# A change to a kernel

A Trainium2 kernel in raw Bass. Each change is traced through the code before it is run; then its result is given, and at the end why.

## The inputs

From the reference program:

~~~python
D_MODEL = 1024
BATCH = 1
SEQ = 256
DEPTH = 2
N_MIXERS = 2
N_HEADS = 16
HEAD_DIM = D_MODEL // N_HEADS
BLOCK_Q = 128
POOL_WINDOWS = (2, 4, 8, 16)
N_POOL_GROUPS = len(POOL_WINDOWS)
POOL_GROUP = D_MODEL // N_POOL_GROUPS
D_FF = 2816
PLE_DIM = 256
EPS = 1e-6
CHUNK = 64
Q_BLOCK = 128
ROPE_THETA = 10000.0
LN_EPS = 1e-5
RMS_EPS = 1e-6
DN_ALPHA = (2 * DEPTH) ** 0.25
DN_BETA = (8 * DEPTH) ** -0.25
N_MLA = (DEPTH + 1) // 2
N_DSA = DEPTH // 2
MLA_HEADS = 8
MLA_NOPE = 128
MLA_ROPE = 64
MLA_V = 128
MLA_Q_RANK = 384
MLA_KV_RANK = 256
MLA_IN = MLA_Q_RANK + MLA_KV_RANK + MLA_ROPE
DSA_HEADS = 8
DSA_HEAD_DIM = D_MODEL // DSA_HEADS
IDX_HEADS = 8
IDX_DIM = 64
DSA_TOPK_MAX = 256
DSA_HD = DSA_HEADS * DSA_HEAD_DIM
DSA_IN = 3 * DSA_HD + IDX_HEADS * IDX_DIM + IDX_DIM + IDX_HEADS
PEER_HEADS = 8
PEER_NKEYS = 128
PEER_EXPERTS = PEER_NKEYS * PEER_NKEYS
PEER_QDIM = 256
PEER_TOPK = 16
PEER_TOK_BLOCK = 128
_drawn_inputs = setup_inputs
def setup_inputs(seed=0):
    out = dict(first_inputs(seed))
    for name, value in second_inputs(seed + 1).items():
        if name != "x":
            out[name + "_2"] = value
    return out
def setup_inputs(seed=0):
    import zlib
    import numpy as np
    out = dict(_drawn_inputs(seed))
    spreads = {}
    factors = {'q_norm': 3.008,
     'k_norm': 3.19,
     'norm_ple': 3.528,
     'mla_q_norm_2': 8.0,
     'mla_kv_norm_2': 8.0}
    for name, (base, spread) in spreads.items():
        noise = np.random.default_rng([zlib.crc32(name.encode()), seed]).standard_normal(out[name].shape)
        drawn = base * np.exp(spread * noise) if base else spread * noise
        out[name] = __import__('jax').numpy.asarray(drawn.astype(out[name].dtype))
    for name, factor in factors.items():
        out[name] = (out[name] * factor).astype(out[name].dtype)
    return out
~~~

## The kernel

This version passes the check below. Parts that the changes do not touch are left out, as marked.

~~~python
import numpy as np
from contextlib import ExitStack, contextmanager
import concourse.bass as bass
from concourse import mybir
F32 = mybir.dt.float32
F32R = mybir.dt.float32r
U32 = mybir.dt.uint32
ALU = mybir.AluOpType
ACT = mybir.ActivationFunctionType
AX_X = mybir.AxisListType.X
P = 128
D = 1024
T = 256
TB = T // P
HALVES = 2
PARTS = TB * HALVES
KD = D // P
# ... lines 18 to 25 left out
H2 = 8
IDX = 64
KEEP = min(256, T // 4)
NK = 128
K16 = 16
UNIT = 1024
RAW, SPLIT = 6, 4
PAIR = 384
NEG = -1e30
# ... lines 35 to 39 left out
IDENT, IOTA, HALF, ONE, QG, KG, G_MLA = 0, 128, 256, 257, 258, 259, 260
# ... lines 41 to 44 left out
A_Q, A_K, A_V, A_QT, A_KT = 0, 2048, 4096, 6144, 8192
# ... lines 46 to 51 left out
M_C, M_QR, M_ROT, M_QRT, M_KRD, M_KRT, M_RA, M_RB, M_SM, M_PT, M_ROPE = (
    0, 2048, 3072, 10240, 11264, 11520, 12288, 13312, 16384, 19456, 27136)
S_I, S_IROT, S_IT, S_KID, S_KIT, S_RA, S_RB, S_SM, S_PT, S_QROT, S_KROT, S_IDX, S_ROPE, S_RELU, S_W, S_SEL = (
# ... lines 55 to 70 left out
    return plan
SPREAD = 8
PAIRS = 3
# ... lines 74 to 79 stand in the diff
    at = 0
    for part, count in unit_plan():
        if part == name:
# ... lines 83 to 134 left out
class Tally:
    def __init__(self, eng, start=()):
        self.eng, self.at, self.step, self.i = eng, dict(start), {}, None
    def value(self, sem):
        v = self.at.get(sem.name, 0)
        return v if self.i is None else v + self.step.get(sem.name, 0) * self.i
    def after(self, sem, n=1):
        self.at[sem.name] = self.at.get(sem.name, 0) + n
        return self.value(sem)
    skip = after
# ... lines 145 to 156 left out
def program(nc, stream, x_in_dram, consts, stickc, poolc, scalec, ropec, lnc, subkeys, out):
    with ExitStack() as ctx:
# ... lines 159 to 169 left out
        act_hi, act_lo = act_both[:, 0], act_both[:, 1]
# ... lines 171 to 181 left out
        small = sb("small", [P, 96])
# ... lines 183 to 187 left out
        ps = ctx.enter_context(nc.psum_tensor("ps", [P, 8, 512], F32))
# ... lines 189 to 191 left out
        unit_used = sem("unit_used")
# ... lines 193 to 210 left out
        part_done = sem("part_done")
# ... lines 212 to 214 left out
        rows_ready = sem("rows_ready")
        turned = sem("turned")
        turned_hi = sem("turned_hi")
        act_ready = sem("act_ready")
        turned_kept = sem("turned_kept")
        acc_kept = sem("acc_kept")
# ... lines 221 to 233 left out
        o_done = sem("o_done")
        o_hi = sem("o_hi")
# ... lines 236 to 239 left out
        s_used = sem("s_used")
        max_ready = sem("max_ready")
        e_done = sem("e_done")
        p_ready = sem("p_ready")
        p_turned = sem("p_turned")
        p_kept = sem("p_kept")
# ... lines 246 to 274 left out
        ident = cst[:, IDENT:IDENT + P]
        iota = cst[:, IOTA:IOTA + P]
        def area(at, n):
            return arena[:, at:at + n]
        def tok(at, n):
            return area(at, TB * n).rearrange("p (b n) -> p b n", b=TB)
# ... lines 281 to 286 left out
        q_tok, k_tok, v_tok = tok(A_Q, D), tok(A_K, D), tok(A_V, D)
        qT, kT = blk(A_QT, KD), blk(A_KT, KD)
# ... lines 289 to 312 left out
        def query_unit(u):
# ... lines 314 to 316 left out
            if s < RAW + SPLIT:
                return split_room[:, s - RAW, :]
            at = UNIT * (s - RAW - SPLIT)
            return query_room[:, at:at + UNIT]
        near = pad[:, 0:HOT * 4 * NK].rearrange("p (s n) -> p s n", n=NK)
        gate_cells = nc.dram_tensor("gate_cells", [NK * NK * T, 1], F32)
        token = sb("token", [P, TB])
        cell, experts = hot[:, 0, :].bitcast(U32), hot[:, 1, :]
        both_rows = nc.dram_tensor("both_rows", [NK * NK, 2 * D], F32)
# ... lines 326 to 331 stand in the diff
            return PICKS // TB * (n % TB) + K16 * (n // TB)
        def item_units(n):
            u = Q_EARLY + n
# ... lines 335 to 337 left out
        def _(sp):
# ... lines 339 to 343 left out
            def feed(first, end):
                turns = (end - first) // RAW
                if turns:
                    with sp.Fori(0, turns) as i:
                        for u in range(first, first + RAW):
                            sp.wait_ge(unit_used, i * RAW + (u - RAW + 1))
                            sp.dma_start(raw[:, u % RAW, :], stream[i * RAW + source(u)]).then_inc(landed[u % RAW], 16)
                for u in range(first + RAW * turns, end):
                    sp.wait_ge(unit_used, u - RAW + 1)
# ... lines 353 to 361 left out
            for u in range(2 * H2):
                if u < RAW:
                    sp.wait_ge(unit_used, QUERY_1 + u - RAW + 1)
                elif u < QUERY_SLOTS:
                    sp.wait_ge(unit_used, QUERY_1)
                else:
                    sp.wait_ge(unit_used, QUERY_1 + u - QUERY_SLOTS + 1)
# ... lines 369 to 375 left out
        def _(pool):
            t = Tally(pool)
            pool.wait_ge(consts_in, 16)
            def power(src, dst, n, ready=rstd_ready):
                pool.wait_ge(var_ready, t.after(var_ready))
                pool.tensor_tensor(small[:, dst:dst + n], small[:, src:src + n],
                                   cst[:, HALF:HALF + 1].broadcast_to([P, n]), ALU.pow).then_inc(ready, 1)
# ... lines 383 to 387 left out
            def relay(f):
# ... lines 389 to 397 left out
                for n in range(PER_FFN):
                    s = (first + n) % RELAY_OUT
                    pool.wait_ge(relay_turned, first + n + 1)
                    for a in range(4):
                        rows = both_rows[P * (first + n):P * (first + n) + P, T * a:T * a + T]
# ... lines 403 to 425 left out
            def load_gates(copies):
                rows = gate_cells.rearrange("(c i t) o -> c i (t o)", c=NK, i=NK)
# ... lines 428 to 508 left out
        def _(act):
# ... lines 510 to 514 left out
            def split(n=1):
                for _ in range(n):
                    u = units[0]
                    units[0] += 1
                    act.wait_ge(landed[u % RAW], t.after(landed[u % RAW], 16))
                    free = t.after(unit_used)
                    if u >= SPLIT:
                        act.wait_ge(unit_used, free)
                    act.activation(w_hi[:, u % SPLIT, :], raw[:, u % RAW, :], ACT.Copy).then_inc(hi_done, 1)
            def unit_steps(n):
                return [(landed[s], 16 * n // RAW) for s in range(RAW)] + [(unit_used, n)]
            def square(b, h, first=False):
# ... lines 527 to 531 left out
                act.activation(sq[:, b, half(h)], x[:, b, half(h)], ACT.Square,
                               accum_out=small[:, n:n + 1]).then_inc(stat_ready, 1)
# ... lines 534 to 547 left out
            def turned_ln(n):
                for b in range(4):
                    act.wait_ge(turned, t.after(turned))
                    for k in (2 * b, 2 * b + 1):
                        g = G_LN + 2 * KD * n + k
                        ins = act.activation(xT[:, k, :], ps[:, 4 + b, (k % 2) * T:(k % 2) * T + T], ACT.Identity,
                                             scale=cst[:, g:g + 1], bias=cst[:, g + KD:g + KD + 1])
                    step(ins)
                    act.activation(act_hi[:, 2 * b:2 * b + 2, :], xT[:, 2 * b:2 * b + 2, :],
                                   ACT.Copy).then_inc(turned_hi, 1)
            def turned_whole(n, b):
                for bank in range(4):
                    act.wait_ge(turned, t.after(turned))
                    for k in (2 * bank, 2 * bank + 1):
                        g = G_LN + 2 * KD * n + k
                        at = T * (k % 2) + P * b
                        ins = act.activation(query_x[:, k, P * b:P * b + P], ps[:, bank, at:at + P], ACT.Identity,
                                             scale=cst[:, g:g + 1], bias=cst[:, g + KD:g + KD + 1])
                    ins.then_inc(x_turned, 1)
            def keep_turned(dst, banks, gain=1.0):
                for n, b in enumerate(banks):
                    act.wait_ge(turned, t.after(turned))
                    act.activation(dst[:, 512 * n:512 * n + 512], ps[:, b, :], ACT.Copy,
                                   scale=gain).then_inc(turned_kept, 1)
            def product_done():
                act.wait_ge(unit_used, t.value(unit_used))
            def keep_acc(dst, s, n=D, func=ACT.Copy, roots=0):
                product_done()
                if roots:
                    act.wait_ge(scale_ready, TB * roots)
                for b in range(TB):
                    scale = small[:, 16 + b:17 + b] if roots else 1.0
                    ins = act.activation(dst[:, b, :], acc(s, n)[:, b, :], func, scale=scale)
                ins.then_inc(acc_kept, 1)
# ... lines 582 to 584 left out
            def early_norm(g, pending, first=False, at=4):
# ... lines 586 to 600 left out
            def ffn():
                def chunk(s, units_after=1, splits=3, spread_roots=False):
                    act.wait_ge(unit_used, t.value(unit_used) + units_after)
                    act.activation(two(gate_up_low[:, s, :]), ps[:, 4 + 2 * s:6 + 2 * s, T:2 * T],
                                   ACT.Copy).then_inc(low_kept, 1)
                    split()
                    if spread_roots:
                        act.wait_ge(roots_spread, t.after(roots_spread))
                        act.activation(spread, ps[:, 0, 0:T], ACT.Copy).then_inc(roots_kept, 1)
# ... lines 610 to 613 left out
                    act.activation(h_hi[:, s, :], prod[:, s, :], ACT.Copy).then_inc(h_hi_ready, 1)
# ... lines 615 to 620 left out
            def stick_breaking():
# ... lines 622 to 624 left out
                def output_high(p):
                    act.wait_ge(o_done, t.after(o_done))
                    act.activation(act_hi[:, p, :].rearrange("p (b q) -> p b q", b=TB), mixed(p),
                                   ACT.Copy).then_inc(o_hi, 1)
                def softplus(p):
                    act.wait_ge(size_done, p + 1)
                    step(act.activation(sizes(p), sizes(p), ACT.Exp, scale=-1.0))
# ... lines 632 to 639 left out
                for p in range(2, N_PAIRS):
                    weights_of(p)
                    output_high(p - 1)
# ... lines 643 to 652 stand in the diff
                        act.wait_ge(max_ready, t.after(max_ready))
                        for b, (lo, hi) in enumerate(((0, P), (P, PAIR))):
                            ins = act.activation(sm[:, n, lo:hi], sm[:, n, lo:hi], ACT.Exp,
                                                 bias=stats[:, 2 * n + b:2 * n + b + 1],
                                                 accum_out=stats[:, 16 + 2 * n + b:17 + 2 * n + b])
# ... lines 658 to 666 stand in the diff
                    act.activation(sq[:, b, :], x[:, b, :], ACT.Square,
                                   bias=small[:, 12 + b:13 + b],
                                   accum_out=small[:, 4 + b:5 + b]).then_inc(stat_ready, 1)
# ... lines 670 to 674 left out
            def keep_query(u, used, b=0):
                act.wait_ge(unit_used, used + u + 1)
                act.activation(area(E_Q + T * u + P * b, T - P * b), ps[:, 4 + u % 2, P * b:T],
                               ACT.Copy).then_inc(query_kept, 1)
            def keep_scores(h, b=0):
                act.wait_ge(scores_done, t.after(scores_done))
                act.activation(area(E_S + 512 * h + T * b, 512 - T * b), ps[:, 6 + h % 2, T * b:512],
                               ACT.Copy).then_inc(score_kept, 1)
            def first_block():
                for u in range(2):
                    act.wait_ge(first_query_done, u + 1)
                    act.activation(area(E_Q + T * u, P), ps[:, 4 + u, 0:P], ACT.Copy).then_inc(first_query_kept, 1)
                act.wait_ge(first_scores_done, 1)
                act.activation(area(E_S, T), ps[:, 6, 0:T], ACT.Copy).then_inc(first_score_kept, 1)
            def gathered():
                used = QUERY_1
# ... lines 691 to 695 left out
                def diagonals(g):
                    act.wait_ge(weight_ready, g + 1)
                    for p in GROUPS[g]:
                        if p >= DIAG_RING:
                            act.wait_ge(up_used, p - DIAG_RING + 1)
                        act.activation(diags[:, p % DIAG_RING, :], ident, ACT.Copy,
                                       scale=weights[:, p:p + 1]).then_inc(diag_ready, 1)
# ... lines 703 to 729 left out
            for i in range(DEPTH):
# ... lines 731 to 760 left out
                for b in range(TB):
                    act.activation(sigma[:, b, :], acc(0)[:, b, :], ACT.Sigmoid,
                                   scale=small[:, 16 + b:17 + b]).then_inc(sigma_ready, 1)
            t.skip(x_ready, PARTS)
            for i in range(DEPTH):
# ... lines 766 to 770 left out
                if i == 0:
                    c_tok = tok(M_C, 704)
                    split(KD - 1)
                    act.wait_ge(unit_used, t.value(unit_used) + 1)
                    for lo, hi in ((0, Q_RANK), (Q_RANK, 704)):
                        for b in range(TB):
                            ins = act.activation(c_tok[:, b, lo:hi], acc(0, 704)[:, b, lo:hi], ACT.Copy)
                        ins.then_inc(acc_kept, 1)
# ... lines 779 to 785 left out
                    act.wait_ge(acc_kept, KEPT_MLA)
# ... lines 787 to 795 left out
                    ins.then_inc(acc_kept, 1)
# ... lines 797 to 800 left out
                    act.activation(area(M_KRT, T), ps[:, 3, 0:T], ACT.Copy).then_inc(turned_kept, 1)
                    act.preload_act_table_set("exp_and_others")
                    split(3)
                    keep_turned(area(M_QRT, 1024), range(2, 4))
                    product_done()
                    for b in range(4):
                        ins = act.activation(area(A_QT + 512 * b, 512), ps[:, 4 + b, :], ACT.Copy)
                    ins.then_inc(acc_kept, 1)
                    split(2)
                    product_done()
                    for b in range(4):
                        ins = act.activation(area(A_KT + 512 * b, 512), ps[:, b, :], ACT.Copy)
# ... lines 813 to 819 stand in the diff
                        for h in heads:
                            act.wait_ge(i_done, t.after(i_done))
                            if h >= 2:
                                act.wait_ge(relu_used, t.after(relu_used))
                            act.activation(relu[:, h % 2, :], ps[:, 4 + h % 4, 0:PAIR],
                                           ACT.Relu).then_inc(relu_done, 1)
                    split(KD)
                    keep_acc(tok(S_I, 584), 0, 584)
                    split(4)
                    keep_turned(area(S_IT, 1024), range(2))
                    act.wait_ge(turned, t.after(turned))
                    act.activation(area(S_KIT, T), ps[:, 2, 0:T], ACT.Copy).then_inc(turned_kept, 1)
                    split(4)
                    keep_acc(q_tok, 1)
                    split(4)
                    relus(range(4))
                    split(2)
                    relus(range(4, H2))
# ... lines 838 to 850 stand in the diff
                    turned_whole(2 * i, 1)
# ... lines 852 to 858 stand in the diff
                used = t.value(unit_used)
                for u in range(2 * H2):
                    if u == 2:
                        keep_scores(0)
                    keep_query(u, used)
# ... lines 864 to 869 left out
                for c in range(NK):
                    if c >= NK - ITEMS:
                        act.wait_ge(scores_taken, c - (NK - ITEMS) + 1)
                    act.wait_ge(unit_used, t.value(unit_used) + 1)
# ... lines 874 to 881 left out
                def chunk_high(c):
                    act.wait_ge(weighted, c + 1)
                    act.activation(act_hi[:, c % RING, :], keep[:, c, :], ACT.Copy).then_inc(eh_hi, 1)
# ... lines 885 to 893 left out
        def _(dve):
# ... lines 895 to 900 left out
            def split(n=1):
                for _ in range(n):
                    u = units[0]
                    units[0] += 1
                    dve.wait_ge(hi_done, t.after(hi_done))
                    dve.tensor_tensor(w_lo[:, u % RAW, :], raw[:, u % RAW, :],
                                      w_hi[:, u % SPLIT, :].bitcast(F32), ALU.subtract).then_inc(lo_done, 1)
            def product_done(pending=0):
                dve.wait_ge(unit_used, t.at[hi_done.name] + pending - SPLIT)
# ... lines 910 to 959 left out
            def ffn():
# ... lines 961 to 994 left out
                dve.tensor_scalar(small[:, 20:22], small[:, 16:18], 0.5, None, ALU.mult).then_inc(half_roots, 1)
# ... lines 996 to 1005 left out
            def head_norm(rows, scale, eps):
                dve.wait_ge(acc_kept, t.after(acc_kept))
                flat = rows.rearrange("p b n -> p (b n)")
# ... lines 1009 to 1011 left out
                step(dve.tensor_reduce(small[:, 32:64], sqf.rearrange("p (h d) -> p h d", d=HD), AX_X, ALU.add))
                dve.tensor_scalar(small[:, 32:64], small[:, 32:64], scale, eps, ALU.mult,
                                  ALU.add).then_inc(var_ready, 1)
                split(4)
                dve.wait_ge(rstd_ready, t.after(rstd_ready))
                heads = flat.rearrange("p (h d) -> p h d", d=HD)
# ... lines 1018 to 1026 stand in the diff
                ahead = area(A_STICKC, P)
                dve.tensor_scalar(neg_tri, ahead, -1.0, None, ALU.add)
                dve.tensor_scalar(neg_mask, ahead, -1.0, 2.0 ** 99, ALU.add, ALU.mult)
                dve.tensor_scalar(neg_ones, area(A_STICKC + PAIR + P, P), -1.0, None, ALU.mult).then_inc(terms_ready, 1)
                dve.wait_ge(terms_ready, 1)
            def stick_breaking():
# ... lines 1033 to 1043 left out
                def output_low(p):
                    dve.wait_ge(o_hi, t.after(o_hi))
                    dve.tensor_tensor(act_lo[:, p, :].rearrange("p (b q) -> p b q", b=TB), mixed(p),
                                      act_hi[:, p, :].bitcast(F32).rearrange("p (b q) -> p b q", b=TB),
                                      ALU.subtract).then_inc(act_ready, 1)
# ... lines 1049 to 1064 left out
            def rope(dst, src, ra, rb, at, half):
# ... lines 1066 to 1074 left out
                step(dve.tensor_tensor(b2, x1, sin, ALU.mult))
                dve.tensor_tensor(dst[:, :, :, 0:half], a1, b1, ALU.subtract)
                return dve.tensor_tensor(dst[:, :, :, half:2 * half], a2, b2, ALU.add)
# ... lines 1078 to 1095 stand in the diff
                        for b, (lo, hi) in enumerate(parts):
                            ins = dve.tensor_reduce(stats[:, 2 * n + b:2 * n + b + 1], sm[:, n, lo:hi], AX_X,
                                                    ALU.max, negate=True)
                        ins.then_inc(max_ready, 1)
                    if 1 <= n <= H2:
                        m = n - 1
                        dve.wait_ge(e_done, t.after(e_done))
                        step(dve.reciprocal(stats[:, 32 + 2 * (m % 8):34 + 2 * (m % 8)], stats[:, 16 + 2 * m:18 + 2 * m]))
                        for b, (lo, hi) in enumerate(parts):
# ... lines 1105 to 1112 stand in the diff
            def mean(b):
                at = 8 + HALVES * b
                step(dve.tensor_tensor(small[:, at:at + 1], small[:, at:at + 1], small[:, at + 1:at + 2], ALU.add))
                dve.tensor_scalar(small[:, 12 + b:13 + b], small[:, at:at + 1], -1.0 / D, None,
                                  ALU.mult).then_inc(mean_ready, 1)
            def layer_norm(pending=1):
                for n in range(PARTS):
                    b, c = part(n, pending)
# ... lines 1121 to 1124 left out
                for b in range(TB):
                    dve.wait_ge(stat_ready, t.after(stat_ready))
                    inverse_root(b, small[:, 4 + b:5 + b], LN_EPS)
                    for h in range(HALVES):
                        dve.tensor_scalar(x[:, b, half(h)], x[:, b, half(h)], small[:, 12 + b:13 + b],
                                          small[:, 16 + b:17 + b], ALU.add, ALU.mult).then_inc(rows_ready, 1)
            def finish_block(b, loaded, value):
                dve.wait_ge(loaded, value)
# ... lines 1133 to 1175 left out
            for i in range(DEPTH):
# ... lines 1177 to 1183 left out
                if i == 0:
# ... lines 1185 to 1188 left out
                    low_with_gain(1, ps[:, 4, T:2 * T], G_MLA).then_inc(act_ready, 1)
                    dve.wait_ge(turned_hi, t.after(turned_hi))
                    low_with_gain(2, ps[:, 5, 0:T], G_MLA).then_inc(act_ready, 1)
                    dve.wait_ge(acc_kept, t.after(acc_kept, 2))
# ... lines 1193 to 1210 left out
                    ins.then_inc(rows_ready, 1)
                    dve.wait_ge(rstd_ready, t.after(rstd_ready))
                    step(dve.tensor_scalar(small[:, 22:24], small[:, 16:18], (P + ROPE) ** -0.5, None, ALU.mult))
                    split(3)
                    dve.wait_ge(acc_kept, t.after(acc_kept))
                    rope(heads_of(M_ROT, H2, ROPE), heads_of(M_QR, H2, ROPE), heads_of(M_RA, H2, ROPE),
                         heads_of(M_RB, H2, ROPE), tables, 32).then_inc(rows_ready, 1)
                    dve.wait_ge(turned_hi, t.after(turned_hi))
                    low_with_gain(3, ps[:, 2, 0:T], G_MLA)
                    low_with_gain(4, ps[:, 2, T:2 * T], G_MLA).then_inc(act_ready, 1)
                    split(3)
# ... lines 1222 to 1228 stand in the diff
                    dve.wait_ge(rope_in, t.after(rope_in, 16))
                    tables = (S_ROPE, S_ROPE + 64)
                    wide = (S_ROPE + 512, S_ROPE + 640)
                    i_tok = tok(S_I, 584)
                    kid = tok(S_KID, P)
# ... lines 1234 to 1238 left out
                    dve.tensor_copy(kid[:, :, IDX:P], kid[:, :, 0:IDX]).then_inc(rows_ready, 1)
                    split(KD)
                    dve.wait_ge(acc_kept, t.after(acc_kept))
                    rope(heads_of(S_QROT, H2, P), heads_of(A_Q, H2, P), heads_of(S_RA, H2, P),
                         heads_of(S_RB, H2, P), wide, 64).then_inc(rows_ready, 1)
                    relu, score = blk(S_RELU, 2, PAIR), area(S_IDX, PAIR)
                    def index_score(heads):
                        for h in heads:
                            dve.wait_ge(relu_done, t.after(relu_done))
                            for b, (lo, hi) in enumerate(((0, P), (P, PAIR))):
# ... lines 1249 to 1252 left out
                                else:
                                    ins = dve.scalar_tensor_tensor(score[:, lo:hi], r, w, score[:, lo:hi],
# ... lines 1255 to 1262 left out
                    work, sel = area(S_W, PAIR), area(S_SEL, PAIR)
                    step(dve.tensor_tensor(work, score, area(S_ROPE + 128, PAIR), ALU.add))
                    dve.wait_ge(acc_kept, t.after(acc_kept))
# ... lines 1266 to 1286 stand in the diff
                def scratch(n):
                    room = area(E_ROWS + 2 * D * (ROW_RING - 1), 2 * D) if (i, n) == (1, 0) else pad
                    return (room[:, X_P1:X_P1 + T], room[:, X_CA:X_CA + T], room[:, X_CB:X_CB + T],
# ... lines 1290 to 1366 left out
                def half_index(lo):
                    _, _, _, eq, key = scratch(0)
                    some, c = slice(lo, lo + 8), slice(lo, lo + 8)
                    both = lambda a: a.rearrange("p (f k) -> p f k", f=2)
# ... lines 1371 to 1548 left out
        def _(pe):
            t = Tally(pe)
            units = [0]
            def unit():
                pe.wait_ge(lo_done, t.after(lo_done))
                units[0] += 1
                return units[0] - 1
            def mm3(dst, lhs, rhs, first, last, **kw):
                pe.matmul(dst, lhs[0], rhs[0], start=first, stop=False, **kw)
                pe.matmul(dst, lhs[0], rhs[1], start=False, stop=False, **kw)
                return pe.matmul(dst, lhs[1], rhs[0], start=False, stop=last, **kw)
            def w(s, lo, n):
                return w_hi[:, s % SPLIT, lo:lo + n], w_lo[:, s % RAW, lo:lo + n]
            def a(k, lo=0, n=T):
                return act_hi[:, k, lo:lo + n], act_lo[:, k, lo:lo + n]
            def rows(set_, n_units, n=D, fresh=True, at=0, then={}, by_part=False, late=()):
                for k in range(n_units):
                    if (fresh and k % 2 == 0) or k in late:
                        pe.wait_ge(act_ready, t.after(act_ready))
                    s = unit()
                    for b in range(TB):
                        lhs = a(at + k, P * b, P)
                        for lo in range(0, n, 512):
                            m = min(512, n - lo)
                            ins = mm3(ps[:, 4 * set_ + 2 * b + lo // 512, 0:m], lhs, w(s, lo, m), k == 0,
                                      k == n_units - 1)
                            if by_part and k == n_units - 1 and (b, lo) != (TB - 1, 512):
                                ins.then_inc(part_done, 1)
                    ins.then_inc(unit_used, 1)
                    if k in then:
                        then[k]()
# ... lines 1580 to 1584 left out
            def turn_rows(src, banks):
                for n, bank in enumerate(banks):
                    turn([src[:, :, P * k:P * k + P] for k in (2 * n, 2 * n + 1)], bank)
# ... lines 1588 to 1658 left out
            def stick_breaking():
                pe.wait_ge(turned_kept, t.after(turned_kept, 4))
                pe.wait_ge(terms_ready, 1)
                def logits(p):
                    if p >= 4:
                        pe.wait_ge(act_ready, t.after(act_ready))
# ... lines 1665 to 1677 left out
                def mix(p):
                    pe.wait_ge(w_exp, p + 1)
                    for h in range(2):
                        e, v = logw[:, 2 * p + h, :], slice(HD * (2 * p + h), HD * (2 * p + h) + HD)
                        o = mixed(p)[64 * h:64 * h + 64]
                        pe.matmul(o[:, 0, :], v_tok[:, 0, v], e[:, 0:P], start=True, stop=True, skip_group_check=True)
                        pe.matmul(o[:, 1, :], v_tok[:, 0, v], e[:, P:T], start=True, stop=False, skip_group_check=True)
                        ins = pe.matmul(o[:, 1, :], v_tok[:, 1, v], e[:, T:PAIR], start=False, stop=True,
                                        skip_group_check=True)
                    ins.then_inc(o_done, 1)
                logits(0)
                logits(1)
                pe.wait_ge(acc_kept, t.after(acc_kept))
# ... lines 1691 to 1694 left out
                mix(0)
                for p in range(2, N_PAIRS):
                    sums(p)
                    if p + 2 < N_PAIRS:
                        logits(p + 2)
# ... lines 1700 to 1744 stand in the diff
                    turn_by_halves(x, loaded=x_in)
                else:
                    late_norm(4 * i, 0)
                ffn()
                late_norm(4 * i + 1)
                if i == 0:
                    def turn_keys():
                        pe.wait_ge(rows_ready, t.after(rows_ready))
                        pe.wait_ge(turned_kept, t.after(turned_kept, 4))
                        turn_rows(k_tok, range(4))
                    rows(0, KD)
                    rows(1, KD, fresh=False)
                    pe.wait_ge(acc_kept, t.after(acc_kept))
                    pe.wait_ge(rows_ready, t.after(rows_ready))
                    turn_rows(q_tok, range(4))
                    pe.wait_ge(acc_kept, t.after(acc_kept))
# ... lines 1761 to 1763 left out
                else:
                    rows(0, KD)
                    pe.wait_ge(acc_kept, t.after(acc_kept))
                    pe.wait_ge(pool_in, t.after(pool_in, 32))
                    mats = area(A_POOLC, 2048).rearrange("p (g b t) -> p g b t", g=4, b=TB)
                    for bank in range(4):
                        for n in range(2):
                            c = slice(P * (2 * bank + n), P * (2 * bank + n) + P)
                            dst = ps[:, 4 + bank, T * n:T * n + T]
# ... lines 1773 to 1776 left out
                    pe.wait_ge(act_ready, t.after(act_ready, 4))
                    s0, s1 = unit(), unit()
                    for b in range(TB):
                        for g in range(4):
                            dst = ps[:, 2 * b + g // 2, T * (g % 2):T * (g % 2) + T]
                            mm3(dst, a(2 * g, P * b, P), w(s0, T * g, T), True, False)
                            ins = mm3(dst, a(2 * g + 1, P * b, P), w(s1, T * g, T), False, True)
                            if g % 2 and (b, g) != (TB - 1, 3):
                                ins.then_inc(part_done, 1)
                    ins.then_inc(unit_used, 2)
# ... lines 1787 to 1793 left out
                for b in range(TB):
                    for h in range(HALVES):
# ... lines 1796 to 1798 left out
                        if (b, h) != (TB - 1, HALVES - 1):
                            ins.then_inc(part_done, 1)
                ins.then_inc(unit_used, 3)
                pe.wait_ge(sigma_ready, t.after(sigma_ready, TB))
            t.skip(x_ready, PARTS * (4 * DEPTH - 1))
            for i in range(DEPTH):
# ... lines 1805 to 1809 left out
                if i == 0:
# ... lines 1811 to 1813 left out
                    pe.wait_ge(acc_kept, t.after(acc_kept))
                    turn(c[0:2], 4)
                    turn(c[2:3], 5)
                    pe.wait_ge(acc_kept, t.after(acc_kept))
                    pe.wait_ge(act_ready, t.after(act_ready, 2))
# ... lines 1819 to 1822 left out
                    ins.then_inc(unit_used, 1)
# ... lines 1824 to 1826 left out
                    ins.then_inc(unit_used, 1)
                    pe.wait_ge(rows_ready, t.after(rows_ready))
                    turn(c[3:5], 2)
                    turn([krd], 3)
                    def head_features(first_bank, depth, at, rope_kept=False):
                        for n in range(H2 * depth):
                            if n % 8 == 0:
                                if n:
                                    ins.then_inc(unit_used, 1)
                                s = unit()
                                if n and rope_kept:
                                    pe.wait_ge(turned_kept, t.after(turned_kept, 2))
# ... lines 1839 to 1841 left out
                        ins.then_inc(unit_used, 1)
                    head_features(4, 3, 0)
                    pe.wait_ge(act_ready, t.after(act_ready))
                    pe.wait_ge(turned_kept, t.after(turned_kept))
                    pe.wait_ge(rows_ready, t.after(rows_ready))
                    turn_rows(tok(M_ROT, 512), range(2, 4))
                    pe.wait_ge(acc_kept, t.after(acc_kept))
                    head_features(0, 2, 3, True)
                    pe.wait_ge(acc_kept, t.after(acc_kept))
                    rows(1, 2, fresh=False, at=3)
                    pe.wait_ge(acc_kept, t.after(acc_kept))
                    qrT, krT = blk(M_QRT, 4), area(M_KRT, T)
# ... lines 1854 to 1860 stand in the diff
                        pe.wait_ge(acc_kept, t.after(acc_kept))
                        pe.wait_ge(rows_ready, t.after(rows_ready))
                        turn_rows(tok(S_IROT, 512), range(2))
                        turn([tok(S_KID, P)], 2)
                    def logits(heads):
                        for h in heads:
                            if h >= 4:
                                pe.wait_ge(relu_done, t.after(relu_done))
                            r = slice(64 * (h % 2), 64 * (h % 2) + 64)
# ... lines 1870 to 1873 left out
                    def first_logits():
                        pe.wait_ge(acc_kept, t.after(acc_kept))
                        logits(range(4))
                    rows(0, KD, 584)
                    rows(1, KD, fresh=False, then={3: turn_indexer})
# ... lines 1879 to 1894 stand in the diff
                    s = unit()
                    for k in range(KD):
                        if k in then:
                            then[k]()
                        if fresh and k % 2 == 0:
                            pe.wait_ge(act_ready, t.after(act_ready))
                        ins = mm3(ps[:, 4 + bank, 0:T], w(s, P * k, P), a(k), k == 0, k == KD - 1)
                    ins.then_inc(unit_used, 1)
                def whole_features(u, lo=0, hi=T):
# ... lines 1904 to 1909 left out
                    if hi == T:
                        ins.then_inc(unit_used, 1)
# ... lines 1912 to 1926 left out
                def scores(h):
                    if h == 0:
                        pe.wait_ge(subkeys_in, t.after(subkeys_in, 16))
                    pe.wait_ge(query_kept, 2 * H2 * i + 2 * h + 2)
                    if h >= 2:
                        pe.wait_ge(score_kept, H2 * i + h - 1)
                    for b in range(TB):
                        for f in range(2):
                            ins = pe.matmul(ps[:, 6 + h % 2, T * b + NK * f:T * b + NK * f + NK],
                                            queries[:, 2 * h + f, P * b:P * b + P], keys[:, 2 * h + f, :],
                                            start=True, stop=True)
                    ins.then_inc(scores_done, 1)
                def rows_gathered():
                    def use_rows(g):
                        for p in GROUPS[g]:
# ... lines 1942 to 1944 left out
                            for half in range(2):
# ... lines 1946 to 1949 left out
                                if p == PICKS - 1 and half == 0:
                                    ins.then_inc(part_done, 1)
# ... lines 1952 to 2096 left out
def _shape_tables():
# ... lines 2098 to 2119 left out
    mask = np.where(chunk[None, :] <= chunk[:, None], 0.0, NEG)
# ... lines 2121 to 2148 left out
~~~

## The check

Each version is built for the chip and then run in the instruction-level simulator with its race detector on. The run must end, and the outputs must be finite and agree with the reference within bounds. A version can fail by a data race, a semaphore race, a deadlock, NaN or inf, wrong values, a read of memory that it has not written, or a refusal by the build. The simulator fills memory that was never written with NaN and refuses most reads of bytes that still belong to an earlier tile.

## Change 1, to the kernel above

~~~diff
--- before.py
+++ after.py
@@ -74,6 +74,9 @@
 POOL_HOT, ACT_HOT = 2, 2
 TOPK_STEPS = 14
 KEPT_MLA = 3 + 1 + 2
+SCORE_BANK, WEIGHT_BANK, MIX_BANK = (0, 1, 2, 3, 4, 5, 4, 5), 6, 7
+MLA_LAG, DSA_LAG = 2, 3
+MLA_SPLITS, DSA_SPLITS = range(5, 10), range(2, 10)
 N_UNITS = sum(n for _, n in unit_plan()) + SPLIT
 N_UNITS += N_UNITS % RAW
 def unit_at(name, n):
@@ -326,6 +329,8 @@
         index = area(E_INDEX, PICKS).bitcast(U32)
         dots, gelus, gates, weights = (hot[:, n, :] for n in range(4))
         diags, row = blk(E_DIAG, DIAG_RING, NK), blk(E_ROWS, ROW_RING, 2 * D)
+        def head_out():
+            return ps[:, MIX_BANK, 0:T]
         def half(h):
             return slice(D // HALVES * h, D // HALVES * h + D // HALVES)
         def column(n):
@@ -643,10 +648,10 @@
                     if p + 2 < N_PAIRS:
                         softplus(p + 2)
                 output_high(N_PAIRS - 1)
-            def heads_high(k, bank):
+            def heads_high(k):
                 act.wait_ge(o_done, t.after(o_done))
-                act.activation(act_hi[:, k, :], ps[:, bank, 0:T], ACT.Copy).then_inc(o_hi, 1)
-            def attention(sm_at, pt_at):
+                act.activation(act_hi[:, k, :], head_out(), ACT.Copy).then_inc(o_hi, 1)
+            def attention(sm_at, pt_at, splits):
                 sm, pT = blk(sm_at, H2, PAIR), blk(pt_at, H2, PAIR)
                 for n in range(H2 + 2):
                     if n < H2:
@@ -658,9 +663,11 @@
                         ins.then_inc(e_done, 1)
                     if 1 <= n <= H2:
                         act.wait_ge(p_turned, t.after(p_turned))
-                        act.activation(pT[:, n - 1, :], ps[:, 4 + (n - 1) % 2, 0:PAIR], ACT.Copy).then_inc(p_kept, 1)
+                        act.activation(pT[:, n - 1, :], ps[:, WEIGHT_BANK, 0:PAIR], ACT.Copy).then_inc(p_kept, 1)
                     if n >= 2:
-                        heads_high(n - 2, 6 + n % 2)
+                        heads_high(n - 2)
+                    if n in splits:
+                        split()
             def layer_norm(blocks=range(TB)):
                 for b in blocks:
                     act.wait_ge(mean_ready, t.after(mean_ready))
@@ -813,7 +820,7 @@
                     ins.then_inc(acc_kept, 1)
                     split(2)
                     keep_acc(v_tok, 1)
-                    attention(M_SM, M_PT)
+                    attention(M_SM, M_PT, MLA_SPLITS)
                 else:
                     relu = blk(S_RELU, 2, PAIR)
                     def relus(heads):
@@ -838,13 +845,13 @@
                     t.skip(relu_used, 2)
                     split(2)
                     keep_acc(k_tok, 0)
-                    split(KD)
+                    split(2)
+                    keep_turned(area(A_QT, 2048), range(4))
+                    split(2)
+                    keep_turned(area(A_KT, 2048), range(4))
                     keep_acc(v_tok, 1)
-                    keep_turned(area(A_QT, 2048), range(4))
-                    keep_turned(area(A_KT, 2048), range(4, 8))
-                    attention(S_SM, S_PT)
+                    attention(S_SM, S_PT, DSA_SPLITS)
                 if i == 1:
-                    split(KD - SPLIT)
                     layer_norm()
                     turned_whole(2 * i, 0)
                     first_block()
@@ -852,7 +859,7 @@
                     gathered()
                     layer_norm([1])
                     continue
-                split(KD - 1)
+                split(KD - 1 - len(MLA_SPLITS))
                 layer_norm()
                 split()
                 turned_ln(2 * i)
@@ -1018,9 +1025,9 @@
                 dve.tensor_tensor(heads, heads, small[:, 64:96].unsqueeze(2).broadcast_to([P, 32, HD]),
                                   ALU.mult).then_inc(rows_ready, 1)
                 split(KD - 5)
-            def heads_low(k, bank):
+            def heads_low(k):
                 dve.wait_ge(o_hi, t.after(o_hi))
-                dve.tensor_tensor(act_lo[:, k, :], ps[:, bank, 0:T], act_hi[:, k, :].bitcast(F32),
+                dve.tensor_tensor(act_lo[:, k, :], head_out(), act_hi[:, k, :].bitcast(F32),
                                   ALU.subtract).then_inc(act_ready, 1)
             def stick_terms():
                 dve.wait_ge(stick_in, 16)
@@ -1078,18 +1085,19 @@
             def heads_of(at, h, d, row=None, off=0):
                 row = row or h * d
                 return tok(at, row)[:, :, off:off + h * d].rearrange("p b (h d) -> p b h d", h=h)
-            def attention(sm_at, mask, scale):
+            def attention(sm_at, mask, scale, splits):
                 sm = blk(sm_at, H2, PAIR)
                 parts = ((0, P), (P, PAIR))
-                for n in range(H2 + 3):
+                for n in range(H2 + 2):
                     if n < H2:
                         dve.wait_ge(s_done, t.after(s_done))
+                        score = ps[:, SCORE_BANK[n], :]
                         if isinstance(scale, list):
                             for b, (lo, hi) in enumerate(parts):
-                                ins = dve.scalar_tensor_tensor(sm[:, n, lo:hi], ps[:, n % 4, lo:hi], scale[b],
+                                ins = dve.scalar_tensor_tensor(sm[:, n, lo:hi], score[:, lo:hi], scale[b],
                                                                mask[:, lo:hi], ALU.mult, ALU.add)
                         else:
-                            ins = dve.scalar_tensor_tensor(sm[:, n, :], ps[:, n % 4, 0:PAIR], scale, mask,
+                            ins = dve.scalar_tensor_tensor(sm[:, n, :], score[:, 0:PAIR], scale, mask,
                                                            ALU.mult, ALU.add)
                         ins.then_inc(s_used, 1)
                         dve.wait_ge(s_used, t.after(s_used))
@@ -1105,8 +1113,10 @@
                             ins = dve.tensor_scalar(sm[:, m, lo:hi], sm[:, m, lo:hi],
                                                     stats[:, 32 + 2 * m + b:33 + 2 * m + b], None, ALU.mult)
                         ins.then_inc(p_ready, 1)
-                    if n >= 3:
-                        heads_low(n - 3, 6 + (n - 3) % 2)
+                    if n >= 2:
+                        heads_low(n - 2)
+                    if n in splits:
+                        split()
             def residual(b, h, c):
                 step(dve.scalar_tensor_tensor(x[:, b, c], x[:, b, c], ALPHA, acc(0)[:, b, c], ALU.mult, ALU.add,
                                               accum_out=small[:, 8 + HALVES * b + h:9 + HALVES * b + h]))
@@ -1222,7 +1232,8 @@
                     split(2)
                     split(2)
                     t.skip(acc_kept, 3)
-                    attention(M_SM, area(M_ROPE + 128, PAIR), [small[:, 22 + b:23 + b] for b in range(TB)])
+                    attention(M_SM, area(M_ROPE + 128, PAIR), [small[:, 22 + b:23 + b] for b in range(TB)],
+                              MLA_SPLITS)
                 else:
                     split(KD)
                     dve.wait_ge(acc_kept, t.after(acc_kept))
@@ -1266,21 +1277,19 @@
                     rope(heads_of(S_KROT, H2, P), heads_of(A_K, H2, P), heads_of(S_RA, H2, P),
                          heads_of(S_RB, H2, P), wide, 64).then_inc(rows_ready, 1)
                     for n in range(KEEP // 8):
-                        if n < KD:
+                        if n < KD - SPLIT:
                             split()
                         dve.max(rank[:, 0:8], work[:, 0:P])
                         step(dve.max(rank[:, 8:16], work[:, P:PAIR]))
                         dve.match_replace(work[:, 0:P], rank[:, 0:8], work[:, 0:P], TAKEN)
                         step(dve.match_replace(work[:, P:PAIR], rank[:, 8:16], work[:, P:PAIR], TAKEN))
-                    split(max(0, KD - KEEP // 8))
                     t.skip(acc_kept)
                     step(dve.tensor_scalar(sel, work, TAKEN / 2, NEG, ALU.is_gt, ALU.mult))
-                    attention(S_SM, sel, P ** -0.5)
+                    attention(S_SM, sel, P ** -0.5, DSA_SPLITS)
                 if i == 1:
-                    split(KD - SPLIT)
                     layer_norm(pending=SPLIT)
                 else:
-                    split(KD - 1)
+                    split(KD - 1 - len(MLA_SPLITS))
                     layer_norm()
                     turned_ln()
                     split()
@@ -1700,45 +1709,55 @@
                     mix(p - 1)
                 mix(N_PAIRS - 1)
                 pe.wait_ge(act_ready, t.after(act_ready, 2))
-            def attention(sm_at, pt_at, terms, values_pending=False):
+            def attention(sm_at, pt_at, terms, lag):
                 sm, pT = blk(sm_at, H2, PAIR), blk(pt_at, H2, PAIR)
+                used, ready = t.value(s_used), t.value(act_ready)
                 def scores(h):
-                    if h >= 4:
-                        pe.wait_ge(s_used, t.after(s_used))
-                    s, both = ps[:, h % 4, :], terms(h)
+                    if h >= 6:
+                        pe.wait_ge(s_used, used + h - 1)
+                    s, both = ps[:, SCORE_BANK[h], :], terms(h)
                     for lo, q0, keys in ((0, 0, P), (P, P, T)):
                         for n, (k, q) in enumerate(both):
                             ins = pe.matmul(s[:, lo:lo + keys], q[:, q0:q0 + P], k[:, 0:keys], start=n == 0,
                                             stop=n == len(both) - 1)
                     ins.then_inc(s_done, 1)
+                def turn_weights(h):
+                    pe.wait_ge(p_ready, t.after(p_ready))
+                    for c in range(3):
+                        ins = pe.transpose(ps[:, WEIGHT_BANK, P * c:P * c + P], sm[:, h, P * c:P * c + P], ident)
+                    ins.then_inc(p_turned, 1)
+                def mix(h):
+                    pe.wait_ge(p_kept, t.after(p_kept))
+                    if h >= 1:
+                        pe.wait_ge(act_ready, ready + h)
+                    o, v = head_out(), slice(P * h, P * h + P)
+                    pe.matmul(o, v_tok[:, 0, v], pT[:, h, 0:T], start=True, stop=False)
+                    pe.matmul(o[:, P:T], v_tok[:, 1, v], pT[:, h, T:PAIR], start=False, stop=True).then_inc(o_done, 1)
+                def project(h):
+                    if h == 0:
+                        pe.wait_ge(s_used, used + 4)
+                    pe.wait_ge(act_ready, ready + h + 1)
+                    s = unit()
+                    for b in range(TB):
+                        for lo in (0, 512):
+                            ins = mm3(ps[:, 2 * b + lo // 512, :], a(h, P * b, P), w(s, lo, 512), h == 0, h == H2 - 1)
+                            if h == H2 - 1 and (b, lo) != (TB - 1, 512):
+                                ins.then_inc(part_done, 1)
+                    ins.then_inc(unit_used, 1)
                 for h in range(4):
                     scores(h)
-                if values_pending:
-                    pe.wait_ge(acc_kept, t.after(acc_kept))
-                for n in range(1, H2 + 2):
-                    if n <= H2:
-                        h = n - 1
-                        pe.wait_ge(p_ready, t.after(p_ready))
-                        if h >= 2:
-                            pe.wait_ge(p_kept, t.after(p_kept))
-                        for c in range(3):
-                            ins = pe.transpose(ps[:, 4 + h % 2, P * c:P * c + P],
-                                               sm[:, h, P * c:P * c + P], ident)
-                        ins.then_inc(p_turned, 1)
-                    if n >= 2:
-                        h = n - 2
-                        if h == 0 or h == H2 - 1:
-                            pe.wait_ge(p_kept, t.after(p_kept))
-                        if h >= 2:
-                            pe.wait_ge(act_ready, t.after(act_ready))
-                        o, v = ps[:, 6 + h % 2, :], slice(P * h, P * h + P)
-                        pe.matmul(o[:, 0:T], v_tok[:, 0, v], pT[:, h, 0:T], start=True, stop=False)
-                        pe.matmul(o[:, P:T], v_tok[:, 1, v], pT[:, h, T:PAIR], start=False,
-                                  stop=True).then_inc(o_done, 1)
-                    if n + 3 < H2:
-                        scores(n + 3)
-                t.skip(s_used, 4)
-                pe.wait_ge(act_ready, t.after(act_ready, 2))
+                pe.wait_ge(acc_kept, t.after(acc_kept))
+                for n in range(H2 + lag):
+                    if n < H2:
+                        turn_weights(n)
+                    if n >= lag:
+                        project(n - lag)
+                    if n < H2:
+                        mix(n)
+                        if n + 4 < H2:
+                            scores(n + 4)
+                t.skip(s_used, H2)
+                t.skip(act_ready, H2)
             pe.wait_ge(consts_in, 16)
             for i in range(DEPTH):
                 if i == 0:
@@ -1854,7 +1873,7 @@
                     def terms(h):
                         r = slice(64 * (h % 2), 64 * (h % 2) + 64)
                         return (kT[:, h, :], qT[:, h, :]), (krT[r, :], qrT[r, h // 2, :])
-                    attention(M_SM, M_PT, terms, True)
+                    attention(M_SM, M_PT, terms, MLA_LAG)
                 else:
                     qiT, kiT = blk(S_IT, 4), area(S_KIT, T)
                     def turn_indexer():
@@ -1879,16 +1898,17 @@
                     pe.wait_ge(turned_kept, t.after(turned_kept, 3))
                     rows(0, KD, fresh=False, then={3: first_logits, 5: lambda: logits(range(4, H2))})
                     pe.wait_ge(relu_done, t.after(relu_done, 4))
-                    rows(1, KD, fresh=False)
-                    pe.wait_ge(acc_kept, t.after(acc_kept))
-                    pe.wait_ge(rows_ready, t.after(rows_ready))
-                    turn_rows(tok(S_QROT, D), range(4))
-                    pe.wait_ge(acc_kept, t.after(acc_kept))
-                    pe.wait_ge(rows_ready, t.after(rows_ready))
-                    turn_rows(tok(S_KROT, D), range(4, 8))
-                    pe.wait_ge(turned_kept, t.after(turned_kept, 8))
-                    attention(S_SM, S_PT, lambda h: ((kT[:, h, :], qT[:, h, :]),))
-                rows(0, KD, fresh=False, by_part=True)
+                    def turn_q():
+                        pe.wait_ge(acc_kept, t.after(acc_kept))
+                        pe.wait_ge(rows_ready, t.after(rows_ready))
+                        turn_rows(tok(S_QROT, D), range(4))
+                    def turn_k():
+                        pe.wait_ge(turned_kept, t.after(turned_kept, 4))
+                        pe.wait_ge(rows_ready, t.after(rows_ready))
+                        turn_rows(tok(S_KROT, D), range(4))
+                    rows(1, KD, fresh=False, then={2: turn_q, 5: turn_k})
+                    pe.wait_ge(turned_kept, t.after(turned_kept, 4))
+                    attention(S_SM, S_PT, lambda h: ((kT[:, h, :], qT[:, h, :]),), DSA_LAG)
                 if i == 0:
                     norm(x)
                 def expert_features(bank, fresh=False, then={}):
~~~

### Trace

1. The diff, hunk by hunk.
 - Constants: score banks 0,1,2,3,4,5,4,5, weight bank 6, mix bank 7; lags 2 and 3; `MLA_SPLITS` n=5..9, `DSA_SPLITS` n=2..9.
 - `head_out()`: bank 7, columns 0:T.
 - ACT `heads_high` and `attention`: banks 7 and 6, and splits inside the loop.
 - ACT DSA: `split(KD)` before `keep_acc(v_tok, 1)` becomes `split(2)`, keep q, `split(2)`, keep k; k now comes from banks 0-3. The later `split(KD - SPLIT)` is gone. The MLA tail is `split(2)`.
 - DVE: `heads_low` one trip earlier, score banks, splits; the `match_replace` loop splits four times; tails shortened.
 - PE `attention`: output projection inside the loop, absolute waits on `s_used` and `act_ready`; `rows(0, KD, by_part=True)` removed.
 - PE DSA: the q and k turns move into `rows(1, KD)` through `then={2: turn_q, 5: turn_k}`.

2. Score banks. Can `scores(6)` overwrite bank 4 too early? Its predecessor is head 4, and the wait is `used + 6 - 1 = used + 5`, the fifth score taken. `scores(7)` waits used+6 for bank 5. `project(0)` waits used+4 before writing banks 0-3, so heads 0-3 have been taken. These close.

3. Weight bank 6. `turn_weights(n)` writes it after `mix(n-1)`, which waited for `p_kept` of head n-1. Trip 0 follows `wait_ge(acc_kept, ...)`, meant to cover the v copy out of banks 4-7. Bank 7: `mix(h)` waits `ready + h`, the `heads_low(h-1)` subtraction, and that follows `o_hi`. Both banks have their readers covered inside the loop.

4. Does the MLA loop deadlock? PE n=0: turn 0, mix 0, scores 4. PE n=1: turn 1; mix 1 needs ready+1 from DVE n=2, which needs scores 2 (issued up front), `e_done` 1 and `o_hi` 0. PE n=2: turn 2 needs DVE n=3; then project 0, mix 2, scores 6 with used+5 from DVE n=4, whose score 4 was issued at n=0. ACT's split at n=5 needs project 0 (PE n=2); the split at n=9 needs project 4 (PE n=6), whose unit was split at n=5. PE n=9, project 7, takes the unit split at n=8. No cycle appears.

5. MLA split totals: 5 inside, `KD - 1 - 5 = 2` after, then 1, making 8 as before. Semaphore totals: `s_used` skips 8 (formerly 4 waits and 4 skipped), `act_ready` skips 8 (formerly 6 and 2). `part_done` rises three times in project 7, at the same (b, lo) as `by_part` gave. These agree.

6. DSA split totals on ACT: formerly 8 + 4 = 12, now 2 + 2 + 8 = 12. DVE: formerly 8 + 4, now 4 + 8. The sums agree, but a sum does not say what each intermediate wait means. `keep_acc` begins with `product_done()`, which is `act.wait_ge(unit_used, t.value(unit_used))`, and `t.value` moves once per split through `free = t.after(unit_used)`. Does it still reach the end of v?

7. The meaning of that value: split u reuses the w_hi slot of u-4 and waits for the count that frees it. The starting offset of ACT's tally is in lines left out, but the calls printed fix the relation. MLA: `split(KD - 1)`, then wait `t.value + 1`, is one eight-unit product. The MLA v product, `rows(1, 2, ...)`, has `split(2)` before `keep_acc(v_tok, 1)`. DSA: q has 4+4 splits before its keep and k has 4+2+2. Each keep of the DSA layer waits for as many further uses as there were splits since the previous keep.

8. Apply it to v. Let B be the value of `unit_used` when the k product ends. At `keep_acc(k_tok, 0)` ACT waits B, with units V0..V3 already split. Then `split(2)` handles V4, V5 with waits B+1, B+2. After the q copies, `split(2)` handles V6, V7 with waits B+3, B+4. `keep_acc(v_tok, 1)` then waits `unit_used >= B+4`. PE's `rows(1, KD, ...)` still increments once per k for 8 units, so v is complete only at B+8. The diff has removed four of the eight counts that this wait rested on.

9. Does the new k turn supply the missing order? PE runs k=0..5, increments to B+6, and calls `turn_k`, filling banks 0-3. ACT's `keep_turned(area(A_KT, 2048), range(4))` waits for those `turned` increments. So ACT knows only that units V0..V5 are done. PE then goes on with k=6 and k=7: per unit, b=0,1 and two 512-column halves, three matmuls each, into `ps[:, 4 + 2*b + lo//512, :]`, banks 4-7. V6 and V7 were split by ACT before the k copies, so PE needs nothing from ACT's v copy to proceed.

10. ACT meanwhile runs `ins = act.activation(dst[:, b, :], acc(s, n)[:, b, :], func, ...)` with s=1, n=1024, reading the set-1 accumulator, banks 4-7, for b=0 then b=1. Its wait at B+4 is already met. Nothing orders that read against the k=6 and k=7 writes: B+7 and B+8 are not awaited, and the next `split()` wait (DSA n=2, B+5) comes after the copy. The engines have separate streams, and the Trainium skill's PSUM page says TensorE writing and ScalarE reading one bank and quadrant at once is a collision.

11. Could the time of the four k copies hide it? The k copies are four 512-column activations; after `turn_k`, PE has 24 matmuls of up to 512 columns, with DVE's split of V6 and V7 also in their path. Time is no ordering in any case, and the race detector works on ordering. PE's `wait_ge(acc_kept, ...)` inside `attention` orders later PE work after the copy, not the copy after k=7.

12. Remaining DSA places. `turn_q` waits `acc_kept` for k, which frees banks 0-3, and `turn_k` waits four `turned_kept` before reusing them. The final four `turned_kept` cover kT before scores. With lag 3, project 0 at n=3 takes O0, split at n=2. `heads_high(0)` overwrites act_hi only after `o_done`, when PE has finished the v rows. DVE's four in-loop splits cover V4..V7, so PE reaches v's end. None of these hangs before the v copy.

13. Weighing: the v copy in the DSA layer may read banks 4-7 with two of eight contributions still being accumulated. The missing order is present on every schedule and is reported before the wrong v values could reach the output comparison. A data race on PSUM is forecast; wrong values would be its consequence.

Verdict before the run: it fails with a data race (chance of passing: 4 in 100).

### Result

The version failed with a data race.

~~~text
PsumBankConflict: PSUM bank conflict (core 0): Activation READ(ps) and the earlier PE WRITE(ps) both use PSUM bank 4, partitions 0-31, and nothing orders them: the earlier instruction is PE instruction #10895 and engine Activation is only synchronized with PE instructions through #10892.
Prior Instruction I-19996 :  PE Matmult out=[dt.float32@ps_set+2048:[[4096, 128], [1, 512]]] in=[dt.float32r@w_hi_51_set+3072:[[4096, 128], [1, 512]], dt.float32r@act_both_49_set+3584:[[4096, 128], [1, 128]]] start_tensor_calc=False stop_tensor_calc=False tile_size=(128, 128) tile_position=(0, 0) 
Current Instruction I-6893 : ACT Activation wait:S[unit_used]>=653 out=[dt.float32@arena_set+4096:[[32768, 128], [1, 1024]]] in=[dt.float32@ps_set+2048:[[4096, 128], [1, 1024]], 0, 1, 0] func=ActivationFunctionType.Copy 
~~~

## Trying a fix

Steps 8 to 10 found it. The Activation is the v copy, waiting for 653, B+4; PE instruction #10895 is V6's third matmul into bank 4, beyond the #10892 ACT knows of. ACT must wait for B+8; its splits can stay inside `attention`.

~~~diff
--- before.py
+++ after.py
@@ -850,4 +850,5 @@
                     split(2)
                     keep_turned(area(A_KT, 2048), range(4))
+                    act.wait_ge(unit_used, t.value(unit_used) + SPLIT)
                     keep_acc(v_tok, 1)
                     attention(S_SM, S_PT, DSA_SPLITS)
~~~

The wait reaches 657, after V7, so banks 4-7 are complete before the copy. ACT has already split V6 and V7, DVE splits them in its `match_replace` loop, and PE needs no v copy until `attention`, so no cycle arises. The tally does not move, and O0 to O7 keep their splits. What remains is a fault hidden behind the first, mainly an overlap of arena areas whose offsets are left out, now used in a new order. Chance of passing: 87 in 100.

The patched version passed the check.

The run confirms that with the wait for 657 the DSA v copy passes the bank check, and that no arena overlap or hang stood behind it in the simulator; the patched version was not run on a chip. The patch cures the fault. It gives up only the overlap of the copy with the last two units of its own product; the turns and splits stay where the change put them. The 653 wait inside `keep_acc` is now redundant.

## Why change 1 failed

The deciding rule is that accesses of two engines to one PSUM bank and quadrant must be ordered against each other, which the message's bank check and the Trainium skill's PSUM page both ask for. On the chip an ordered read of a partial sum is allowed, but this copy needs the finished product, so it must be ordered after the product's last write. Before the change, `split(KD)` between the k and v copies raised `t.value(unit_used)` by eight, the length of the v product.

A chip could be harmed, depending on when the two engines arrive: that page measures a TensorE write that meets a ScalarE read of one bank and quadrant as a `PSUM_COLLISION` with wrong data, and a copy taken before k=7 would lack terms anyway.

The trace in hindsight. Step 8 decided it by its count, step 9 showed how far the k turn orders ACT, and step 10 named the unawaited writes. These three hold.

Step 7 inferred the tally's offset around left-out lines from the printed calls; the message bears that out. Step 11's doubt about timing is settled: the checker wants an order. The hang doubts of steps 4 and 12 and the bank reuse of steps 2 and 3 are settled for the simulator by the patched version, which passed. No run showed a second fault.

To carry over. When splits that run ahead of a product are moved past the copy of its result, recount what a wait of the form `t.value(unit_used)` reaches and compare it with the product's last increment; matching split totals do not show this.
